# A change to a kernel

A Trainium2 kernel in Tile for eight cores. Each change is traced through the code before it is run; then its result is given, and at the end why.

## The inputs

From the reference program:

~~~python
D_MODEL = 1024
BATCH = 1
SEQ = 128
DEPTH = 2
DEC_BATCH = 1
DEC_SEQ = 128
PAST_LEN = 128
GRID_W = 64
N_MIXERS = 2
N_CONV_LAYERS = (DEPTH + 1) // 2
N_ATTN_LAYERS = DEPTH // 2
CONV_WIDTH = 31
CONV_PAD = CONV_WIDTH // 2
N_HEADS = 16
N_KV_HEADS = 4
HEAD_DIM = 64
GQA_GROUP = N_HEADS // N_KV_HEADS
ATTN_WIDTH = N_HEADS * HEAD_DIM
WINDOW = 128
BAND_BLOCK = WINDOW
ROPE_THETA = 10000.0
ROPE_PAIRS = HEAD_DIM // 4
N_EXPERTS = 64
N_EXPERT_GROUPS = 8
TOPK_GROUPS = 4
TOP_K = 8
D_EXPERT = 256
D_SHARED = 256
ROUTED_SCALE = 2.5
MOE_BLOCK = 128
NORM_EPS = 1e-6
N_ADA = 6
kernel_name = 'hybrid_conv_swa_moe_diffusion_step'
~~~

The reference program's inputs, by name, type and shape, before any split over the cores:

~~~text
x_prompt: bfloat16 [1, 128, 1024]
x_sample: bfloat16 [1, 128, 1024]
cache_k: bfloat16 [1, 1, 128, 4, 64]
cache_v: bfloat16 [1, 1, 128, 4, 64]
c: bfloat16 [1, 1024]
c_ctx: bfloat16 [1024]
ada_w: bfloat16 [2, 1024, 6144]
ada_b: bfloat16 [2, 6144]
norm_mix: bfloat16 [2, 1024]
norm_ffn: bfloat16 [2, 1024]
conv_w1: bfloat16 [1, 1024, 2048]
conv_b1: bfloat16 [1, 2048]
conv_dw: bfloat16 [1, 31, 1024]
conv_dw_b: bfloat16 [1, 1024]
conv_norm: bfloat16 [1, 1024]
conv_w2: bfloat16 [1, 1024, 1024]
conv_b2: bfloat16 [1, 1024]
attn_wqkv: bfloat16 [1, 1024, 1536]
attn_q_norm: bfloat16 [1, 64]
attn_k_norm: bfloat16 [1, 64]
attn_sink: bfloat16 [1, 16]
attn_wo: bfloat16 [1, 1024, 1024]
router_w: bfloat16 [2, 1024, 64]
router_bias: bfloat16 [2, 64]
exp_w_gate: bfloat16 [2, 64, 1024, 256]
exp_w_up: bfloat16 [2, 64, 1024, 256]
exp_w_down: bfloat16 [2, 64, 256, 1024]
sh_w_gate: bfloat16 [2, 1024, 256]
sh_w_up: bfloat16 [2, 1024, 256]
sh_w_down: bfloat16 [2, 256, 1024]
~~~

## The kernel

This version passes the check below. Lines that stand in the diff are not repeated here, as marked.

~~~python
import numpy as np
import concourse.bass as bass
from concourse import mybir
from concourse.kernels.custom_comms.mesh import tile_mesh_allgather_device, tile_mesh_alltoall_device
BF = mybir.dt.bfloat16
F32 = mybir.dt.float32
ACT = mybir.ActivationFunctionType
ALU = mybir.AluOpType
AX = mybir.AxisListType
M8 = ("core_a", "core_b", "hbm")
# ... lines 11 to 16 stand in the diff
        "ada_b": (None, M8),
        "conv_dw": (None, None, M8),
        "conv_dw_b": (None, M8),
        "cache_k": (None, None, None, ("core_a", "core_b"), None),
        "cache_v": (None, None, None, ("core_a", "core_b"), None),
        "attn_sink": (None, M8),
        "exp_w_gate": (None, M8, None, None),
        "exp_w_up": (None, M8, None, None),
        "exp_w_down": (None, M8, None, None),
        "sh_w_gate": (None, None, M8),
        "sh_w_up": (None, None, M8),
        "sh_w_down": (None, M8, None),
    }
def _rope_tables():
    inv = 10000.0 ** (-np.arange(16, dtype=np.float32) / np.float32(16))
    t = np.arange(128)
    row, col = (t // 64).astype(np.float32), (t % 64).astype(np.float32)
    out = np.zeros((128, 2, 64), np.float32)
    for i, pos in enumerate((row, col)):
        ang = pos[:, None] * inv[None, :].astype(np.float32)
        c, s = np.cos(ang), np.sin(ang)
        o = 32 * i
        out[:, 0, o:o + 16] = c
        out[:, 0, o + 16:o + 32] = c
        out[:, 1, o:o + 16] = -s
        out[:, 1, o + 16:o + 32] = s
    return out.reshape(128, 128)
class Loader:
    def __init__(self, tc, depth):
        self.tc, self.depth, self.sent = tc, depth, []
    def __call__(self, out, in_):
        d = self.tc.nc.sync.dma_start(out=out, in_=in_)
        if len(self.sent) >= self.depth:
            self.tc.add_manual_dep(
                d.ins, self.sent[-self.depth].ins.name,
                mybir.DependencyInfo(mybir.DependencyClass.Sync, mybir.DependencyReason.DATA),
                reason="load depth")
        self.sent.append(d)
# ... lines 55 to 60 stand in the diff
        tc.sbuf_pool(name="b2p", bufs=7) as b2p,
        tc.sbuf_pool(name="f4p", bufs=6) as f4p,
        tc.sbuf_pool(name="ew", bufs=8) as ewp,
# ... lines 64 to 73 stand in the diff
        def f4():
            return f4p.tile([128, 8, 129], F32, name="f4")
        def b2():
            return b2p.tile([128, 8, 128], BF, name="b2")
        def gather(out, in_):
            tile_mesh_allgather_device(tc, out, in_, "R p f -> S p R f", replica_groups=G)
        def kp(a):
            return a.rearrange("(k p) f -> p k f", p=128)
        def ew():
            return ewp.tile([128, 3, 2048], BF, name="ew")
        early = ew()[:].rearrange("p a b -> p (a b)")
# ... lines 85 to 120 stand in the diff
        def load_small(l):
            load(rw[l][:], kp(ins["router_w"][l]))
            load(shg[l][:, :, 0:32], kp(ins["sh_w_gate"][l]))
# ... lines 124 to 132 stand in the diff
                w = ew()
                for i, nm in enumerate(("exp_w_gate", "exp_w_up")):
                    d = w[:, i].rearrange("p (k f) -> p k f", k=8)
                    v = kp(ins[nm][l, e])
                    for q in range(2):
                        load(d[:, 4 * q:4 * q + 4], v[:, 4 * q:4 * q + 4])
                d = w[:, 2].rearrange("p (k f) -> p k f", k=2)
                v = kp(ins["exp_w_down"][l, e])
                for q in range(2):
# ... lines 142 to 156 stand in the diff
            load(kc[:, i], ins["cache_k"][0, 0, :, 0])
        load(vc[:], ins["cache_v"][0, 0, :, 0])
        nw = wk.tile([128, 3, 64], BF, name="nw")
        load(nw[:, 0], ins["attn_q_norm"][0].partition_broadcast(128))
        load(nw[:, 1], ins["attn_q_norm"][0].partition_broadcast(128))
        load(nw[:, 2], ins["attn_k_norm"][0].partition_broadcast(128))
        snk = wk.tile([128, 2], BF, name="snk")
        load(snk[:], ins["attn_sink"][0].partition_broadcast(128))
# ... lines 165 to 170 stand in the diff
                         pattern=[[-1, 128]], channel_multiplier=1)
        ident = cp.tile([128, 128], BF, name="ident")
        V.tensor_copy(ident[:], ident_f[:])
        one = cp.tile([128, 1], BF, name="one")
# ... lines 175 to 183 stand in the diff
        sc = cp.tile([128, 2, 16], BF, name="sc")
# ... lines 185 to 255 stand in the diff
            for s in range(2):
                for x in range(2):
                    for d in range(8):
                        T.matmul(ps[:, s], sh[:, x, d, s:s + 1].to_broadcast([128, 128]), w[:, d],
                                 start=(x == 0 and d == 0), stop=(x == 1 and d == 7))
            out = cp.tile([128, 2, n], F32, name=name)
# ... lines 262 to 288 stand in the diff
            t8 = t((128, 8), "t8")
# ... lines 290 to 303 stand in the diff
                for e in range(e4, e4 + 4):
# ... lines 305 to 348 stand in the diff
                V.tensor_tensor(hh[:], sg[:], uw[:], ALU.mult)
                return hh
            def down(e, hh):
                wd = experts[e][:, 2].rearrange("p (k f) -> p k f", k=2)
                for d in range(8):
                    for f in range(2):
                        T.matmul(acc[:, d], wd[:, f, 128 * d:128 * d + 128], hh[:, f], start=False,
# ... lines 356 to 367 stand in the diff
                sl = slice(2 * q, 2 * q + 2)
# ... lines 369 to 378 stand in the diff
            xsq = b2()
            xss = wk.tile([128, 1], F32, name=f"xss{s}")
            A_.activation(xsq[:].rearrange("p a b -> p (a b)"), xt[:, s], ACT.Square, accum_out=xss[:])
            y = f4()
            xp = bank((128, 8, 128), BF)
            for d in range(8):
# ... lines 385 to 487 stand in the diff
                    T.matmul(qp[:], src_[:, k], wq[:, k], start=(x == 0 and k == 0), stop=(x == 1 and k == 7))
            qkv = t((128, 256), "qkv")
# ... lines 490 to 503 stand in the diff
            if s == 0:
                V.tensor_tensor(h3(qkb[:, 0:192]), h3(qw[:]), ssb, ALU.mult)
            else:
                t1 = t((128, 192), "t1")
                t2 = t((128, 192), "t2")
                V.tensor_tensor(h3(t1[:]), h3(qw[:]), rope[:, 0].unsqueeze(1).to_broadcast([128, 3, 64]), ALU.mult)
                qs = qw[:].rearrange("p (h g two d) -> p h g two d", h=3, two=2, d=16)
                ts = t2[:].rearrange("p (h g two d) -> p h g two d", h=3, two=2, d=16)
                rs_ = rope[:, 1].rearrange("p (g two d) -> p g two d", two=2, d=16)
                for two in range(2):
                    for g_ in range(2):
                        V.tensor_tensor(ts[:, :, g_, two], qs[:, :, g_, 1 - two],
# ... lines 516 to 527 stand in the diff
            nm = t((128, 2), "nm")
            den = t((128, 2), "aden")
            es = t((128, 2), "es")
            p32 = f4()[:].rearrange("p a b -> p (a b)")[:, 0:2 * n].rearrange("p (a b) -> p a b", a=2)
            sp = [bank((128, n)) for hh in range(2)]
            for hh in range(2):
                rr = slice(64 * hh, 64 * hh + 64)
                T.matmul(sp[hh][:, 0:128], qkT[rr, 0], qkT[rr, 1], start=True, stop=True)
                if s == 1:
                    T.matmul(sp[hh][:, 128:256], qkT[rr, 0], kcT[rr], start=True, stop=True)
            for hh in range(2):
                V.tensor_reduce(mx[:, hh:hh + 1], sp[hh][:], AX.X, ALU.max)
            V.scalar_tensor_tensor(mx[:], mx[:], 0.125, snkf[:], ALU.mult, ALU.max)
# ... lines 541 to 550 stand in the diff
                for i in range(m):
# ... lines 552 to 557 stand in the diff
                T.matmul(op[rr], vb[:], pT[:, hh, 0], start=True, stop=(s == 0))
                if s == 1:
# ... lines 560 to 596 stand in the diff
~~~

## The check

Each version is built for the chip and then run in the instruction-level simulator with its race detector on. The run must end, and the outputs must be finite and agree with the reference within bounds. A version can fail by a data race, a semaphore race, a deadlock, NaN or inf, wrong values, a read of memory that it has not written, or a refusal by the build. The simulator fills memory that was never written with NaN and refuses most reads of bytes that still belong to an earlier tile. Tile gives a tile its slot at its first write; tiles of one tag take their slots in the order in which the code first writes them, while other ready work may be reordered; a deadlock over slots is found when the kernel is built.

## Change 1, to the kernel above

~~~diff
--- before.py
+++ after.py
@@ -11,6 +11,8 @@
 G = [list(range(8))]
 EPS = 1e-6
 NE = 8
+NPE = 21
+DEPTH = 4
 def input_shard_spec():
     return {
         "ada_w": (None, None, M8),
@@ -55,6 +57,7 @@
         return d
 def kernel(tc, ins, outs):
     nc = tc.nc
+    E = mybir.EngineType
     with (
         tc.sbuf_pool(name="const", bufs=1) as cp,
         tc.sbuf_pool(name="wk", bufs=1) as wk,
@@ -64,10 +67,11 @@
         tc.sbuf_pool(name="hp", bufs=3) as hp,
         tc.psum_pool(name="accp", bufs=2) as accp,
         tc.psum_pool(name="bank", bufs=4) as bankp,
+        tc.manual_schedule(engines={E.PE, E.DVE, E.Activation, E.Pool}),
     ):
         pid = nc.sync.partition_id()
         pidv = nc.vector.partition_id()
-        load = Loader(tc, 4)
+        load = Loader(tc, DEPTH)
         V, A_, P_, T = nc.vector, nc.scalar, nc.gpsimd, nc.tensor
         def bank(shape=(128, 512), dt=F32):
             return bankp.tile(list(shape), dt, name="bk")
@@ -85,36 +89,38 @@
         xt = early[:, 0:2048].rearrange("p (s f) -> p s f", s=2)
         dg = early[:, 2048:2048 + 31 * 128].rearrange("p (j f) -> p j f", j=31)
         r8 = lambda a: a.rearrange("(r c) -> r c", c=128)
-        va = wk.tile([64, 128], BF, name="va")
-        vb_ = wk.tile([64, 128], BF, name="vbb")
+        va = wk.tile([32, 128], BF, name="va")
+        vb_ = wk.tile([96, 128], BF, name="vbb")
         V.memset(va[:], 0.0)
         V.memset(vb_[:], 0.0)
         aw = [ew()[:].rearrange("p a b -> p (a b)").rearrange("p (k f) -> p k f", k=8) for l in range(2)]
         awv = [kp(ins["ada_w"][l]) for l in range(2)]
-        A_.dma_start(out=va[0:8], in_=r8(ins["c_ctx"][:]))
-        A_.dma_start(out=va[8:16], in_=r8(ins["c"][0]))
-        A_.dma_start(out=xt[:, 0], in_=ins["x_prompt"][0])
-        A_.dma_start(out=xt[:, 1], in_=ins["x_sample"][0])
-        P_.dma_start(out=va[48:60], in_=ins["ada_b"].rearrange("l (r c) -> (l r) c", c=128))
-        P_.dma_start(out=va[16:32], in_=ins["norm_mix"].rearrange("l (r c) -> (l r) c", c=128))
+        sy = nc.sync
+        for q in range(4):
+            sy.dma_start(out=aw[0][:, 2 * q:2 * q + 2], in_=awv[0][:, 2 * q:2 * q + 2])
+            if q == 0:
+                A_.dma_start(out=va[0:8], in_=r8(ins["c_ctx"][:]))
+                A_.dma_start(out=va[8:16], in_=r8(ins["c"][0]))
+                A_.dma_start(out=va[16:28], in_=ins["ada_b"].rearrange("l (r c) -> (l r) c", c=128))
+        sy.dma_start(out=xt[:, 0], in_=ins["x_prompt"][0])
+        sy.dma_start(out=xt[:, 1], in_=ins["x_sample"][0])
+        P_.dma_start(out=vb_[43:59], in_=ins["norm_mix"].rearrange("l (r c) -> (l r) c", c=128))
         b1 = ins["conv_b1"][0].rearrange("(h r c) -> h r c", h=2, c=128)
-        def load_ada(l):
-            for q in range(4):
-                load(aw[l][:, 2 * q:2 * q + 2], awv[l][:, 2 * q:2 * q + 2])
-        load_ada(0)
         w1 = wk.tile([128, 8, 2, 128], BF, name="w1")
         w1v = ins["conv_w1"][0].rearrange("(k p) (h c) -> p k h c", p=128, h=2)
         for h in range(2):
             load(w1[:, :, 1 - h], w1v[:, :, 1 - h, bass.ds(pid * 128, 128)])
-        load(va[32:48], ins["norm_ffn"].rearrange("l (r c) -> (l r) c", c=128))
-        load(vb_[0:31], ins["conv_dw"][0])
-        load(vb_[31:32], ins["conv_dw_b"][:, :])
-        load(vb_[32:40], r8(ins["conv_norm"][0]))
-        load(vb_[40:41], r8(ins["conv_b2"][0])[bass.ds(pid, 1)])
-        load(vb_[41:42], b1[0, bass.ds(pid, 1)])
-        load(vb_[42:43], b1[1, bass.ds(pid, 1)])
+        P_.dma_start(out=vb_[0:31], in_=ins["conv_dw"][0])
+        P_.dma_start(out=vb_[59:75], in_=ins["norm_ffn"].rearrange("l (r c) -> (l r) c", c=128))
+        P_.dma_start(out=vb_[32:40], in_=r8(ins["conv_norm"][0]))
+        sy.dma_start(out=vb_[31:32], in_=ins["conv_dw_b"][:, :])
+        sy.dma_start(out=vb_[40:41], in_=r8(ins["conv_b2"][0])[bass.ds(pid, 1)])
+        sy.dma_start(out=vb_[41:42], in_=b1[0, bass.ds(pid, 1)])
+        sy.dma_start(out=vb_[42:43], in_=b1[1, bass.ds(pid, 1)])
         w2 = wk.tile([128, 8, 128], BF, name="w2")
         load(w2[:], kp(ins["conv_w2"][0])[:, :, bass.ds(pid * 128, 128)])
+        for q in range(4):
+            load(aw[1][:, 2 * q:2 * q + 2], awv[1][:, 2 * q:2 * q + 2])
         rw = [wk.tile([128, 8, 64], BF, name=f"rw{l}") for l in range(2)]
         shg = [wk.tile([128, 8, 64], BF, name=f"shg{l}") for l in range(2)]
         shd = [wk.tile([64, 1024], BF, name=f"shd{l}") for l in range(2)]
@@ -124,9 +130,15 @@
             load(shg[l][:, :, 32:64], kp(ins["sh_w_up"][l]))
             load(shd[l][32:64], ins["sh_w_down"][l])
         load_small(0)
+        load_small(1)
         rb = wk.tile([128, 2, 64], BF, name="rb")
         load(rb[:], ins["router_bias"][:, :].partition_broadcast(128))
-        load_ada(1)
+        wq = wk.tile([128, 8, 256], BF, name="wq")
+        wqv = kp(ins["attn_wqkv"][0])
+        load(wq[:, :, 0:128], wqv[:, :, bass.ds(pid * 128, 128)])
+        kvh = pid // 2
+        load(wq[:, :, 128:192], wqv[:, :, bass.ds(kvh * 64 + 1024, 64)])
+        load(wq[:, :, 192:256], wqv[:, :, bass.ds(kvh * 64 + 1280, 64)])
         def load_experts(l):
             res = []
             for e in range(NE):
@@ -142,15 +154,8 @@
                     load(d[:, q], v[:, q])
                 res.append(w)
             return res
-        wq = wk.tile([128, 8, 256], BF, name="wq")
-        wqv = kp(ins["attn_wqkv"][0])
-        load(wq[:, :, 0:128], wqv[:, :, bass.ds(pid * 128, 128)])
-        kvh = pid // 2
-        load(wq[:, :, 128:192], wqv[:, :, bass.ds(kvh * 64 + 1024, 64)])
-        load(wq[:, :, 192:256], wqv[:, :, bass.ds(kvh * 64 + 1280, 64)])
         wo = wk.tile([128, 8, 128], BF, name="wo")
         load(wo[:], kp(ins["attn_wo"][0])[:, :, bass.ds(pid * 128, 128)])
-        load_small(1)
         kc = wk.tile([128, 2, 64], BF, name="kc")
         vc = wk.tile([128, 64], BF, name="vc")
         for i in range(2):
@@ -165,6 +170,7 @@
         rope_d = nc.inline_tensor(_rope_tables(), name="rope_tab")
         rope = wk.tile([128, 2, 64], F32, name="rope")
         load(rope[:].rearrange("p a b -> p (a b)"), rope_d[:, :])
+        ex0 = load_experts(0)
         ident_f = cp.tile([128, 128], F32, name="ident_f")
         P_.memset(ident_f[:], 0.0)
         P_.affine_select(out=ident_f[:], in_=ident_f[:], compare_op=ALU.not_equal, fill=1.0, base=0,
@@ -175,9 +181,14 @@
         V.memset(one[:], 1.0)
         mhalf = cp.tile([128, 1], F32, name="mhalf")
         V.memset(mhalf[:], -0.5)
-        vp = bank((128, 64), BF)
-        T.transpose(vp[:], va[:], ident[0:64, 0:64])
-        vec = cp.tile([128, 64], F32, name="vec")
+        upad = [wk.tile([128, 2, 158], BF, name=f"upad{s}") for s in range(2)]
+        uf = [wk.tile([128, 158], F32, name=f"uf{s}") for s in range(2)]
+        for s in range(2):
+            V.memset(upad[s][:], 0.0)
+            V.memset(uf[s][:], 0.0)
+        vp = bank((128, 32), BF)
+        T.transpose(vp[:], va[:], ident[0:32, 0:32])
+        vec = cp.tile([128, 32], F32, name="vec")
         V.tensor_copy(vec[:], vp[:])
         sc32 = cp.tile([128, 16], F32, name="sc32")
         A_.activation(sc32[:], vec[:, 0:16], ACT.Silu)
@@ -185,71 +196,76 @@
         V.tensor_copy(sc[:, 0], sc32[:])
         V.tensor_tensor(sc[:, 1], sc32[:], sc[:, 0], ALU.subtract)
         scv = sc[:].rearrange("p x (s k) -> p k x s", s=2)
-        def ada_part(l):
+        vec2 = cp.tile([128, 96], F32, name="vec2")
+        def ada_own(l):
             ps = bank((128, 6, 4))
-            for j in range(6):
-                for k in range(8):
+            for k in range(8):
+                for j in range(6):
                     T.matmul(ps[:, j].rearrange("p (x s) -> p x s", x=2), aw[l][:, k, 128 * j:128 * j + 128], scv[:, k],
-                             start=(k == 0), stop=(k == 7))
+                             start=(k == 0 and j == 0), stop=(k == 7), skip_group_check=True)
             own = wk.tile([128, 6, 2], F32, name=f"adao{l}")
             V.tensor_tensor(own[:], ps[:, :, 0:2],
-                            vec[:, 48 + 6 * l:54 + 6 * l].unsqueeze(2).to_broadcast([128, 6, 2]), ALU.add)
+                            vec[:, 16 + 6 * l:22 + 6 * l].unsqueeze(2).to_broadcast([128, 6, 2]), ALU.add)
             V.tensor_tensor(own[:], own[:], ps[:, :, 2:4], ALU.add)
             al = cp.tile([128, 8, 12], F32, name=f"ada{l}")
             gather(al[:], own[:].rearrange("p j s -> p (j s)"))
+            return al
+        def ada_use(l, al):
             av = al[:].rearrange("p r (j s) -> p (r j) s", s=2)
             A = []
             sh = []
-            for n, (shift, scale, gcol) in enumerate(((0, 1, 16 + 8 * l), (3, 4, 32 + 8 * l))):
+            for n, (shift, scale, gcol) in enumerate(((0, 1, 43 + 8 * l), (3, 4, 59 + 8 * l))):
                 a = cp.tile([128, 8, 2], F32, name=f"A{l}{n}")
                 V.scalar_tensor_tensor(a[:], av[:, 8 * scale:8 * scale + 8], 1.0,
-                                       vec[:, gcol:gcol + 8].unsqueeze(2).to_broadcast([128, 8, 2]), ALU.add, ALU.mult)
+                                       vec2[:, gcol:gcol + 8].unsqueeze(2).to_broadcast([128, 8, 2]), ALU.add, ALU.mult)
                 A.append(a)
                 st = cp.tile([128, 2, 8, 2], BF, name=f"sh{l}{n}")
-                s_ = av[:, 8 * shift:8 * shift + 8]
-                V.tensor_copy(st[:, 0], s_)
-                V.tensor_tensor(st[:, 1], s_, st[:, 0], ALU.subtract)
                 sh.append(st)
             mine = cp.tile([128, 6, 1, 2], F32, name=f"mine{l}")
-            V.tensor_copy(mine[:], av.rearrange("p (i r) s -> p i r s", r=8)[:, :, bass.ds(pidv, 1)])
-            return av, mine[:, :, 0], A, sh
-        def rstd_of(s, ssum):
+            def rest():
+                for n, shift in enumerate((0, 3)):
+                    s_ = av[:, 8 * shift:8 * shift + 8]
+                    V.tensor_copy(sh[n][:, 0], s_)
+                    V.tensor_tensor(sh[n][:, 1], s_, sh[n][:, 0], ALU.subtract)
+                V.tensor_copy(mine[:], av.rearrange("p (i r) s -> p i r s", r=8)[:, :, bass.ds(pidv, 1)])
+            return (av, mine[:, :, 0], A, sh), rest
+        def rstd_r(s, ssum):
             r = wk.tile([128, 1], F32, name=f"rstd{s}")
             V.tensor_scalar(r[:], ssum, 1.0 / 1024.0, EPS, ALU.mult, ALU.add)
             P_.tensor_tensor(r[:], r[:], mhalf[:], ALU.pow)
+            return r
+        def gathered_r(s, full):
+            ssum = wk.tile([128, 1], F32, name=f"ssum{s}")
+            V.tensor_reduce(ssum[:], full[:, :, 128], AX.X, ALU.add)
+            return rstd_r(s, ssum[:])
+        def r_bcast(s, r):
             ps = bank((128, 128))
             T.matmul(ps[:], r[:].to_broadcast([128, 128]), ident_f[:], start=True, stop=True)
             rs = wk.tile([128, 128], F32, name=f"rs{s}")
             A_.copy(rs[:], ps[:])
-            return r, rs
-        def gathered_rstd(s, full):
-            ssum = wk.tile([128, 1], F32, name=f"ssum{s}")
-            V.tensor_reduce(ssum[:], full[:, :, 128], AX.X, ALU.add)
-            return rstd_of(s, ssum[:])
-        def exchange(s, own, sq_in=None, sq_bias=None):
+            return rs
+        def exchange(s, own):
             sq = wk.tile([128, 128], BF, name=f"sqo{s}")
-            if sq_bias is None:
-                A_.square(sq[:], own[:, 0:128])
-            else:
-                A_.activation(sq[:], sq_in, ACT.Square, bias=sq_bias)
+            A_.square(sq[:], own[:, 0:128])
+            yield 0.6
             ps = bank((128, 1))
             T.matmul(ps[:], sq[:], one[:], start=True, stop=True)
             V.tensor_copy(own[:, 128:129], ps[:])
             full = f4()
             gather(full[:], own[:])
             return full
-        def scale_A(s, full, A):
-            ya = f4()
+        def scale_split(s, full, A):
+            ya, hi, lo = f4(), b2(), b2()
             for q in range(4):
                 sl = slice(2 * q, 2 * q + 2)
                 V.tensor_tensor(ya[:, sl, 0:128], full[:, sl, 0:128], A[:, sl, s:s + 1].to_broadcast([128, 2, 128]), ALU.mult)
-            return ya
-        def split(src):
-            hi, lo = b2(), b2()
-            for q in range(4):
+                A_.copy(hi[:, sl], ya[:, sl, 0:128])
+                if q < 2:
+                    P_.tensor_tensor(lo[:, sl], ya[:, sl, 0:128], hi[:, sl], ALU.subtract)
+                yield 0
+            for q in range(2, 4):
                 sl = slice(2 * q, 2 * q + 2)
-                A_.copy(hi[:, sl], src[:, sl, 0:128])
-                V.tensor_tensor(lo[:, sl], src[:, sl, 0:128], hi[:, sl], ALU.subtract)
+                V.tensor_tensor(lo[:, sl], ya[:, sl, 0:128], hi[:, sl], ALU.subtract)
             return hi, lo
         def bcast_shift(sh, w, n, name):
             ps = bank((128, 2, n))
@@ -262,27 +278,53 @@
             V.tensor_copy(out[:], ps[:])
             return out
         rwf = [wk.tile([128, 8, 64], F32, name=f"rwf{l}") for l in range(2)]
-        def router(l, s, ya, r, shrw):
+        def moe_pre(l, s, ada, full, shrw):
+            av, mine, A, sh = ada
             def t(shape, name):
                 return wk.tile(list(shape), F32, name=f"{name}{s}")
+            r = gathered_r(s, full)
+            ya = f4()
+            for q in range(4):
+                sl = slice(2 * q, 2 * q + 2)
+                V.tensor_tensor(ya[:, sl, 0:128], full[:, sl, 0:128], A[1][:, sl, s:s + 1].to_broadcast([128, 2, 128]), ALU.mult)
+            yield 0.8
+            rs = r_bcast(s, r)
+            yield 0.4
             lg = bank((128, 64))
             for d in range(8):
                 T.matmul(lg[:], ya[:, d, 0:128], rwf[l][:, d], start=(d == 0), stop=(d == 7))
             th = t((128, 64), "th")
             V.scalar_tensor_tensor(th[:], lg[:], r[:], shrw[:, s], ALU.mult, ALU.add)
             A_.activation(th[:], th[:], ACT.Tanh, scale=0.5)
+            yield 0
+            h = b2()
+            yr = f4()
+            def hpart(qs):
+                for q in qs:
+                    sl = slice(2 * q, 2 * q + 2)
+                    V.tensor_mul(yr[:, sl, 0:128], ya[:, sl, 0:128], rs[:].unsqueeze(1).to_broadcast([128, 2, 128]))
+                    for d in range(2 * q, 2 * q + 2):
+                        A_.activation(h[:, d], yr[:, d, 0:128], ACT.Identity, bias=av[:, 24 + d, s:s + 1])
+            hpart((0,))
             scr = t((128, 64), "scr")
             V.tensor_scalar(scr[:], th[:], 0.5, 0.5, ALU.mult, ALU.add)
             ch = t((128, 64), "ch")
             V.tensor_tensor(ch[:], scr[:], rb[:, l], ALU.add)
+            yield 0
+            hpart((1,))
             m8 = t((128, 8, 8), "m8")
             chg = ch[:].rearrange("p (g e) -> p g e", e=8)
             for q in range(8):
                 V.max(m8[:, q], chg[:, q])
+            yield 0
+            hpart((2,))
             gs = t((128, 8), "gs")
             V.tensor_tensor(gs[:], m8[:, :, 0], m8[:, :, 1], ALU.add)
+            yield 0
+            hpart((3,))
             g8 = t((128, 8), "g8")
             V.max(g8[:], gs[:])
+            yield 0
             gm = t((128, 8), "gm")
             V.tensor_scalar(gm[:], gs[:], g8[:, 3:4], -1e30, ALU.is_lt, ALU.mult)
             V.tensor_tensor(chg, chg, gm[:].unsqueeze(2).to_broadcast([128, 8, 8]), ALU.add)
@@ -290,14 +332,17 @@
             W = t((128, 64), "W")
             den = t((128, 1), "den")
             V.max(t8[:], ch[:])
+            yield 0
             V.scalar_tensor_tensor(W[:], ch[:], t8[:, 7:8], scr[:], ALU.is_ge, ALU.mult, accum_out=den[:])
             rd = t((128, 1), "rd")
             V.reciprocal(rd[:], den[:])
+            yield 0
             wo_ = t((128, 8), "wown")
-            V.tensor_scalar(wo_[:], W[:, bass.ds(pidv * 8, 8)], rd[:], 2.5, ALU.mult, ALU.mult)
+            V.tensor_scalar(wo_[:], W[:, bass.ds(pidv * 8, 8)], rd[:], 1.25, ALU.mult, ALU.mult)
             whl = wk.tile([128, 2, 8], BF, name=f"whl{s}")
             V.tensor_copy(whl[:, 0], wo_[:])
             V.tensor_tensor(whl[:, 1], wo_[:], whl[:, 0], ALU.subtract)
+            yield 1.0
             wb = f4()
             for e4 in range(0, 8, 4):
                 bp = bank((128, 4, 128))
@@ -305,44 +350,36 @@
                     for x in range(2):
                         T.matmul(bp[:, e - e4], whl[:, x, e:e + 1].to_broadcast([128, 128]), ident[:], start=(x == 0), stop=(x == 1))
                 A_.copy(wb[:, e4:e4 + 4, 0:128], bp[:])
-            return wb
-        def moe_pre(l, s, ada, full, shrw):
-            av, mine, A, sh = ada
-            r, rs = gathered_rstd(s, full)
-            ya = scale_A(s, full, A[1])
-            wb = router(l, s, ya, r, shrw)
-            h = b2()
-            for q in range(4):
-                sl = slice(2 * q, 2 * q + 2)
-                V.tensor_mul(ya[:, sl, 0:128], ya[:, sl, 0:128], rs[:].unsqueeze(1).to_broadcast([128, 2, 128]))
-                if q % 2:
-                    V.tensor_tensor(h[:, sl], ya[:, sl, 0:128], av[:, 24 + 2 * q:26 + 2 * q, s:s + 1].to_broadcast([128, 2, 128]), ALU.add)
-                else:
-                    for d in range(2 * q, 2 * q + 2):
-                        A_.activation(h[:, d], ya[:, d, 0:128], ACT.Identity, bias=av[:, 24 + d, s:s + 1])
+            yield 0
             return h, wb
-        def moe_dense(l, s, h, wb, experts):
+        def moe_dense(l, s, h, wb, experts, accs):
             acc = accp.tile([128, 8, 128], F32, name="acc")
+            accs.append(acc)
             sp = bank((64, 128))
             for d in range(8):
                 T.matmul(sp[:], shg[l][:, d], h[:, d], start=(d == 0), stop=(d == 7))
-            sh_s = wk.tile([64, 128], F32, name=f"sh_s{s}")
-            A_.activation(sh_s[32:64], sp[0:32], ACT.Silu)
+            sh_s = wk.tile([64, 2, 128], F32, name=f"sh_s{s}")
+            A_.activation(sh_s[32:64, 0], sp[0:32], ACT.Tanh, scale=0.5)
+            A_.mul(sh_s[32:64, 1], sp[0:32], 0.5)
             sh_h = wk.tile([64, 128], BF, name=f"sh_h{s}")
-            V.tensor_tensor(sh_h[32:64], sp[32:64], sh_s[32:64], ALU.mult)
-            for d in range(8):
-                T.matmul(acc[:, d], shd[l][32:64, 128 * d:128 * d + 128], sh_h[32:64], start=(d % 4 == 0), stop=False,
-                         skip_group_check=True)
-            def gate_up(e):
-                w = experts[e]
+            V.scalar_tensor_tensor(sh_s[32:64, 0], sh_s[32:64, 0], 1.0, sh_s[32:64, 1], ALU.add, ALU.mult)
+            V.tensor_tensor(sh_h[32:64], sp[32:64], sh_s[32:64, 0], ALU.mult)
+            yield
+            def gate(e):
                 gu = bank((128, 4, 128))
-                for i in range(2):
-                    ww = w[:, i].rearrange("p (k f) -> p k f", k=8)
-                    for f in range(2):
-                        for k in range(8):
-                            T.matmul(gu[:, 2 * i + f], ww[:, k, 128 * f:128 * f + 128], h[:, k], start=(k == 0), stop=(k == 7))
+                ww = experts[e][:, 0].rearrange("p (k f) -> p k f", k=8)
+                for f in range(2):
+                    for k in range(8):
+                        T.matmul(gu[:, f], ww[:, k, 128 * f:128 * f + 128], h[:, k], start=(k == 0), stop=(k == 7))
                 sg = hp.tile([128, 2, 128], F32, name="sg")
-                A_.activation(sg[:], gu[:, 0:2], ACT.Silu)
+                A_.activation(sg[:], gu[:, 0:2], ACT.Tanh, scale=0.5)
+                return gu, sg
+            def up(e, gu, sg):
+                ww = experts[e][:, 1].rearrange("p (k f) -> p k f", k=8)
+                for f in range(2):
+                    for k in range(8):
+                        T.matmul(gu[:, 2 + f], ww[:, k, 128 * f:128 * f + 128], h[:, k], start=(k == 0), stop=(k == 7))
+                V.scalar_tensor_tensor(sg[:], sg[:], 1.0, gu[:, 0:2], ALU.add, ALU.mult)
                 uw = hp.tile([128, 2, 128], F32, name="uw")
                 V.tensor_tensor(uw[:], gu[:, 2:4], wb[:, e:e + 1, 0:128].to_broadcast([128, 2, 128]), ALU.mult)
                 hh = hp.tile([128, 2, 128], BF, name="hh")
@@ -356,12 +393,20 @@
                                  stop=(e == NE - 1 and f == 1), skip_group_check=True)
             prev = None
             for e in range(NE):
-                hh = gate_up(e)
+                gu, sg = gate(e)
+                yield
+                hh = up(e, gu, sg)
+                if e == 0:
+                    for d in range(8):
+                        T.matmul(acc[:, d], shd[l][32:64, 128 * d:128 * d + 128], sh_h[32:64], start=(d % 4 == 0), stop=False,
+                                 skip_group_check=True)
+                yield
                 if prev is not None:
                     down(e - 1, prev)
+                    yield
                 prev = hh
             down(NE - 1, prev)
-            return acc
+            yield
         def moe_post(s, acc, mine, own):
             pt = b2()
             for q in range(4):
@@ -369,10 +414,12 @@
                 (A_.copy if q % 2 else V.tensor_copy)(pt[:, sl], acc[:, sl])
             rx = b2()
             tile_mesh_alltoall_device(tc, rx[:], pt[:], replica_groups=G)
+            yield 5.5
             rp = bank((128, 128))
             for q in range(8):
                 T.matmul(rp[:], ident[:], rx[:, q], start=(q == 0), stop=(q == 7))
             V.scalar_tensor_tensor(own[:, 0:128], rp[:], mine[:, 5, s:s + 1], own[:, 0:128], ALU.mult, ALU.add)
+        al0 = ada_own(0)
         own = [cp.tile([128, 129], F32, name=f"own{s}") for s in range(2)]
         y0, rr0 = [], []
         for s in range(2):
@@ -385,103 +432,124 @@
                 T.transpose(xp[:, d], xt[:, s, 128 * d:128 * d + 128], ident[:])
             V.tensor_copy(y[:, 0:4, 0:128], xp[:, 0:4])
             A_.copy(y[:, 4:8, 0:128], xp[:, 4:8])
-            rr0.append(rstd_of(s, xss[:]))
+            rr0.append(rstd_r(s, xss[:]))
             y0.append(y)
-        ada0 = ada_part(0)
+        vp2 = bank((128, 96), BF)
+        T.transpose(vp2[:], vb_[:], ident[0:96, 0:96])
+        V.tensor_copy(vec2[:], vp2[:])
+        rs0 = [r_bcast(s, rr0[s]) for s in range(2)]
+        for j in range(NPE):
+            if j % 3 == 2:
+                A_.activation(dg[:, j], ident[:], ACT.Copy, scale=vec2[:, j:j + 1])
+            else:
+                V.tensor_scalar(dg[:, j], ident[:], vec2[:, j:j + 1], None, ALU.mult)
+        ada0, rest0 = ada_use(0, al0)
         av0, mine0, A0, sh0 = ada0
-        vp2 = bank((128, 64), BF)
-        T.transpose(vp2[:], vb_[:], ident[0:64, 0:64])
-        vec2 = cp.tile([128, 64], F32, name="vec2")
-        V.tensor_copy(vec2[:], vp2[:])
-        for s in range(2):
-            V.tensor_copy(own[s][:, 0:128].unsqueeze(1), y0[s][:, bass.ds(pidv, 1), 0:128])
-        hl = [None, None]
-        bp = bank((128, 2, 4))
-        for half in range(2):
-            for k in range(8):
-                T.matmul(bp[:, half].rearrange("p (x s) -> p x s", x=2), w1[:, k, half], sh0[0][:, :, k],
-                         start=(k == 0), stop=(k == 7))
         cb = wk.tile([128, 2, 2], F32, name="cb")
-        upad = [wk.tile([128, 2, 158], BF, name=f"upad{s}") for s in range(2)]
-        for s in range(2):
-            P_.memset(upad[s][:], 0.0)
-        dwas = []
-        for s in range(2):
-            r, rs = rr0[s]
-            hi, lo = split(scale_A(s, y0[s], A0[0]))
-            if s == 0:
-                V.tensor_tensor(cb[:], bp[:, :, 0:2], vec2[:, 41:43].unsqueeze(2).to_broadcast([128, 2, 2]), ALU.add)
-                V.tensor_tensor(cb[:], cb[:], bp[:, :, 2:4], ALU.add)
-                V.tensor_scalar(cb[:, 1], cb[:, 1], 0.5, None, ALU.mult)
-            up_ = bank((128, 2, 128))
-            for half in (1, 0):
-                for x, src_ in enumerate((hi, lo)):
-                    for k in range(8):
-                        T.matmul(up_[:, half], w1[:, k, half], src_[:, k], start=(x == 0 and k == 0), stop=(x == 1 and k == 7))
-            gt = wk.tile([128, 2, 128], F32, name=f"gt{s}")
-            V.tensor_tensor(gt[:, 1], up_[:, 1], rs[:], ALU.mult)
-            A_.activation(gt[:, 1], gt[:, 1], ACT.Tanh, bias=cb[:, 1, s:s + 1], scale=0.5)
-            V.tensor_tensor(gt[:, 0], up_[:, 0], rs[:], ALU.mult)
-            V.tensor_scalar(gt[:, 1], gt[:, 1], 0.5, 0.5, ALU.mult, ALU.add)
-            V.scalar_tensor_tensor(gt[:, 0], gt[:, 0], cb[:, 0, s:s + 1], gt[:, 1], ALU.add, ALU.mult)
-            V.tensor_copy(upad[s][:, 0, 15:143], gt[:, 0])
-            V.tensor_tensor(upad[s][:, 1, 15:143], gt[:, 0], upad[s][:, 0, 15:143], ALU.subtract)
-            if s == 0:
-                for j in range(31):
-                    if j % 3 == 2:
-                        A_.activation(dg[:, j], ident[:], ACT.Copy, scale=vec2[:, j:j + 1])
-                    else:
-                        V.tensor_scalar(dg[:, j], ident[:], vec2[:, j:j + 1], None, ALU.mult)
-            cps = bank((128, 128))
-            for x in range(2):
-                for j in range(31):
-                    T.matmul(cps[:], dg[:, j], upad[s][:, x, j:j + 128], start=(x == 0 and j == 0), stop=(x == 1 and j == 30))
-            dwo = wk.tile([128, 129], F32, name=f"dwo{s}")
-            V.tensor_scalar(dwo[:, 0:128], cps[:], vec2[:, 31:32], None, ALU.add)
-            dwas.append(exchange(s, dwo, cps[:], vec2[:, 31:32]))
         def mix_residual(s, mine, mp):
             V.scalar_tensor_tensor(own[s][:, 0:128], mp[:], mine[:, 2, s:s + 1], own[s][:, 0:128], ALU.mult, ALU.add)
         gb = wk.tile([128, 2], F32, name="gb")
-        V.tensor_scalar(gb[:], mine0[:, 2], vec2[:, 40:41], None, ALU.mult)
-        fulls = []
-        for s in range(2):
-            dwa = dwas[s]
-            r, rs = gathered_rstd(s, dwa)
-            V.tensor_scalar(own[s][:, 0:128], own[s][:, 0:128], gb[:, s:s + 1], None, ALU.add)
-            sv = f4()
+        side = {}
+        def conv_layer(s):
+            hi, lo = yield from scale_split(s, y0[s], A0[0])
+            yield 0
+            up_ = [bank((128, 128)) for half in range(2)]
+            def part(src_, x, half, ks):
+                for k in ks:
+                    T.matmul(up_[half][:], w1[:, k, half], src_[:, k], start=(x == 0 and k == 0), stop=(x == 1 and k == 7))
+            part(hi, 0, 1, range(8))
+            part(hi, 0, 0, range(8))
+            part(lo, 1, 1, range(8))
+            part(lo, 1, 0, range(8))
+            if s == 0:
+                rest0()
+                bp = bank((128, 2, 4))
+                for half in range(2):
+                    for k in range(8):
+                        T.matmul(bp[:, half].rearrange("p (x s) -> p x s", x=2), w1[:, k, half], sh0[0][:, :, k],
+                                 start=(k == 0), stop=(k == 7))
+                V.tensor_tensor(cb[:], bp[:, :, 0:2], vec2[:, 41:43].unsqueeze(2).to_broadcast([128, 2, 2]), ALU.add)
+                V.tensor_tensor(cb[:], cb[:], bp[:, :, 2:4], ALU.add)
+                V.tensor_scalar(cb[:], cb[:], 0.5, None, ALU.mult)
+            yield 0
+            gt = wk.tile([128, 2, 128], F32, name=f"gt{s}")
+            V.tensor_tensor(gt[:, 1], up_[1][:], rs0[s][:], ALU.mult)
+            A_.activation(gt[:, 1], gt[:, 1], ACT.Tanh, bias=cb[:, 1, s:s + 1], scale=0.5)
+            V.scalar_tensor_tensor(gt[:, 0], up_[0][:], 0.5, rs0[s][:], ALU.mult, ALU.mult)
+            V.tensor_scalar(gt[:, 0], gt[:, 0], cb[:, 0, s:s + 1], None, ALU.add)
+            yield 0
+            u = uf[s][:, 15:143]
+            V.scalar_tensor_tensor(u, gt[:, 1], 1.0, gt[:, 0], ALU.add, ALU.mult)
+            V.tensor_copy(upad[s][:, 0, 15:143], u)
+            V.tensor_tensor(upad[s][:, 1, 15:143], u, upad[s][:, 0, 15:143], ALU.subtract)
+            cps = bank((128, 128))
+            for x in range(2):
+                for j in range(NPE):
+                    T.matmul(cps[:], dg[:, j], upad[s][:, x, j:j + 128], start=(x == 0 and j == 0), stop=(x == 1 and j == NPE - 1))
+            yield 0
+            dwo = wk.tile([128, 129], F32, name=f"dwo{s}")
+            dc = wk.tile([128, 128], F32, name=f"dc{s}")
+            V.tensor_scalar(dc[:], uf[s][:, NPE:NPE + 128], vec2[:, NPE:NPE + 1], vec2[:, 31:32], ALU.mult, ALU.add)
+            for j in range(NPE + 1, 31):
+                V.scalar_tensor_tensor(dc[:], uf[s][:, j:j + 128], vec2[:, j:j + 1], dc[:], ALU.mult, ALU.add)
+            V.tensor_tensor(dwo[:, 0:128], cps[:], dc[:], ALU.add)
+            yield 0
+            dwa = yield from exchange(s, dwo)
+            if s == 1:
+                V.tensor_scalar(gb[:], mine0[:, 2], vec2[:, 40:41], None, ALU.mult)
+                for s_ in range(2):
+                    V.tensor_scalar(own[s_][:, 0:128], own[s_][:, 0:128], gb[:, s_:s_ + 1], None, ALU.add)
+                side["al1"] = ada_own(1)
+                for l in range(2):
+                    (A_.copy if l else V.tensor_copy)(rwf[l][:], rw[l][:])
+                side["shrw0"] = bcast_shift(sh0[1], rw[0], 64, "shrw0")
+            yield 0
+            r = gathered_r(s, dwa)
+            yield 0
+            rs = r_bcast(s, r)
+            yield 0
+            sv, hi, lo = f4(), b2(), b2()
             for q in range(4):
                 sl = slice(2 * q, 2 * q + 2)
                 V.tensor_mul(sv[:, sl, 0:128], dwa[:, sl, 0:128], rs[:].unsqueeze(1).to_broadcast([128, 2, 128]))
                 for d in range(2 * q, 2 * q + 2):
                     A_.activation(sv[:, d, 0:128], sv[:, d, 0:128], ACT.Silu, scale=vec2[:, 32 + d:33 + d])
-            hi, lo = split(sv)
+                yield 0
+                (A_.copy if q % 2 else V.tensor_copy)(hi[:, sl], sv[:, sl, 0:128])
+                (P_ if q % 2 == 0 else V).tensor_tensor(lo[:, sl], sv[:, sl, 0:128], hi[:, sl], ALU.subtract)
+            yield 0
             mp = bank((128, 128))
             for x, src_ in enumerate((hi, lo)):
                 for k in range(8):
                     T.matmul(mp[:], w2[:, k], src_[:, k], start=(x == 0 and k == 0), stop=(x == 1 and k == 7))
+            yield 0
             mix_residual(s, mine0, mp)
-            fulls.append(exchange(s, own[s]))
-        ex0 = load_experts(0)
-        for l in range(2):
-            P_.tensor_copy(rwf[l][:], rw[l][:])
-        shrw0 = bcast_shift(sh0[1], rw[0], 64, "shrw0")
-        pre = [moe_pre(0, s, ada0, fulls[s], shrw0) for s in range(2)]
-        ada1 = ada_part(1)
-        av1, mine1, A1, sh1 = ada1
-        shq = bcast_shift(sh1[0], wq, 256, "shq")
-        shrw1 = bcast_shift(sh1[1], rw[1], 64, "shrw1")
-        snkf = wk.tile([128, 2], F32, name="snkf")
-        V.tensor_copy(snkf[:], snk[:])
-        kcT = wk.tile([128, 128], F32, name="kcT")
-        tc_ = bank((128, 128), BF)
-        T.transpose(tc_[:], kc[:].rearrange("p a d -> p (a d)"), ident[:])
-        V.tensor_copy(kcT[:], tc_[:])
-        nwf = nw[:].rearrange("p h d -> p (h d)")
+            full = yield from exchange(s, own[s])
+            if s == 1:
+                ada1, rest1 = ada_use(1, side["al1"])
+                rest1()
+                side["ada1"] = ada1
+                side["shq"] = bcast_shift(ada1[3][0], wq, 256, "shq")
+                side["shrw1"] = bcast_shift(ada1[3][1], rw[1], 64, "shrw1")
+                snkf = wk.tile([128, 2], F32, name="snkf")
+                V.tensor_copy(snkf[:], snk[:])
+                kcT = wk.tile([128, 128], F32, name="kcT")
+                tc_ = bank((128, 128), BF)
+                T.transpose(tc_[:], kc[:].rearrange("p a d -> p (a d)"), ident[:])
+                V.tensor_copy(kcT[:], tc_[:])
+                side["snkf"], side["kcT"] = snkf, kcT
+            yield 0
+            return (yield from moe_pre(0, s, ada0, full, side["shrw0"]))
         def attention(s, full):
+            mine1, A1, shq, snkf, kcT = side["ada1"][1], side["ada1"][2], side["shq"], side["snkf"], side["kcT"]
+            nwf = nw[:].rearrange("p h d -> p (h d)")
             def t(shape, name, dt=F32):
-                return wk.tile(list(shape), dt, name=f"{name}{s}")
-            r, rs = gathered_rstd(s, full)
-            hi, lo = split(scale_A(s, full, A1[0]))
+                big = {"pb": [128, 2, 256], "pT": [128, 2, 2, 128], "oo": [128, 256]}.get(name, list(shape))
+                ap = wk.tile(big, dt, name=f"at_{name}")
+                return ap[tuple(slice(0, d) for d in shape)]
+            r = gathered_r(s, full)
+            hi, lo = yield from scale_split(s, full, A1[0])
+            yield 0.8
             qp = bank((128, 256))
             for x, src_ in enumerate((hi, lo)):
                 for k in range(8):
@@ -490,14 +558,14 @@
             V.scalar_tensor_tensor(qkv[:], qp[:], r[:], shq[:, s], ALU.mult, ALU.add)
             sq = t((128, 192), "asq")
             A_.square(sq[:], qkv[:, 0:192])
+            qw = t((128, 192), "qw")
+            V.tensor_tensor(qw[:], qkv[:, 0:192], nwf, ALU.mult)
             ss = t((128, 3), "ass")
             V.tensor_reduce(ss[:], sq[:].rearrange("p (h d) -> p h d", h=3), AX.X, ALU.add)
             V.tensor_scalar(ss[:], ss[:], 1.0 / 64.0, EPS, ALU.mult, ALU.add)
             P_.tensor_tensor(ss[:], ss[:], mhalf[:].to_broadcast([128, 3]), ALU.pow)
             vb = t((128, 64), "vb", BF)
-            V.tensor_copy(vb[:], qkv[:, 192:256])
-            qw = t((128, 192), "qw")
-            V.tensor_tensor(qw[:], qkv[:, 0:192], nwf, ALU.mult)
+            A_.copy(vb[:], qkv[:, 192:256])
             qkb = t((128, 256), "qkb")
             ssb = ss[:].unsqueeze(2).to_broadcast([128, 3, 64])
             h3 = lambda a: a.rearrange("p (h d) -> p h d", h=3)
@@ -516,12 +584,14 @@
                                         rs_[:, g_, two].unsqueeze(1).to_broadcast([128, 3, 16]), ALU.mult)
                 V.tensor_tensor(t1[:], t1[:], t2[:], ALU.add)
                 V.tensor_tensor(h3(qkb[:, 0:192]), h3(t1[:]), ssb, ALU.mult)
-            V.tensor_copy(qkb[:, 192:256], qkb[:, 128:192])
+            A_.copy(qkb[:, 192:256], qkb[:, 128:192])
+            yield 3.5
             qkT = t((128, 2, 128), "qkT")
             tp = bank((128, 2, 128))
             for i in range(2):
                 T.transpose(tp[:, i], qkb[:, 128 * i:128 * i + 128], ident_f[:])
             V.tensor_copy(qkT[:], tp[:])
+            yield 0.7
             n = 128 * (s + 1)
             pb = t((128, 2, n), "pb", BF)
             mx = t((128, 2), "mx")
@@ -541,10 +611,12 @@
             V.tensor_scalar(nm[:], mx[:], -1.0, None, ALU.mult)
             for hh in range(2):
                 A_.activation(p32[:, hh], sp[hh][:], ACT.Exp, bias=nm[:, hh:hh + 1], scale=0.125, accum_out=den[:, hh:hh + 1])
+            for hh in range(2):
                 A_.activation(es[:, hh:hh + 1], snkf[:, hh:hh + 1], ACT.Exp, bias=nm[:, hh:hh + 1])
             V.tensor_tensor(es[:], es[:], den[:], ALU.add)
             V.reciprocal(es[:], es[:])
             V.tensor_tensor(pb[:], p32, es[:].unsqueeze(2).to_broadcast([128, 2, n]), ALU.mult)
+            yield 4.0
             m = s + 1
             pT_ps = bank((128, 2, m, 128), BF)
             for hh in range(2):
@@ -552,6 +624,7 @@
                     T.transpose(pT_ps[:, hh, i], pb[:, hh, 128 * i:128 * i + 128], ident[:])
             pT = t((128, 2, m, 128), "pT", BF)
             V.tensor_copy(pT[:], pT_ps[:])
+            yield 0.7
             op = bank((128, 128))
             for hh in range(2):
                 rr = slice(64 * hh, 64 * hh + 64)
@@ -560,37 +633,71 @@
                     T.matmul(op[rr], vc[:], pT[:, hh, 1], start=False, stop=True)
             w = 256 if s == 0 else 128
             oo = t((128, w), "oo", BF)
+            if s == 0:
+                A_.copy(oo[:, 128:192], qkb[:, 128:192])
+                A_.copy(oo[:, 192:256], vb[:])
             V.tensor_copy(oo[:, 0:128], op[:])
-            if s == 0:
-                P_.tensor_copy(oo[:, 128:192], qkb[:, 128:192])
-                P_.tensor_copy(oo[:, 192:256], vb[:])
             oa = t((128, 8, w), "oa", BF) if s == 0 else b2()
             gather(oa[:], oo[:])
+            yield 4.5
             if s == 0:
-                nc.sync.dma_start(out=outs[2][0, 0], in_=oa[:, 0:8:2, 128:192])
-                nc.sync.dma_start(out=outs[3][0, 0], in_=oa[:, 0:8:2, 192:256])
+                side["oa"] = oa
             mp = bank((128, 128))
             for k in range(8):
                 T.matmul(mp[:], wo[:, k], oa[:, k, 0:128], start=(k == 0), stop=(k == 7))
             mix_residual(s, mine1, mp)
-            return exchange(s, own[s])
-        def output(s):
+            return (yield from exchange(s, own[s]))
+        def chain(s, acc):
+            yield from moe_post(s, acc, mine0, own[s])
+            full = yield from exchange(s, own[s])
+            yield 4.5
+            full = yield from attention(s, full)
+            yield 4.5
+            return (yield from moe_pre(1, s, side["ada1"], full, side["shrw1"]))
+        def final(s, acc):
+            yield from moe_post(s, acc, side["ada1"][1], own[s])
+            yield 0.5
             tp = bank((128, 128))
             T.transpose(tp[:], own[s][:, 0:128], ident_f[:])
             ob = wk.tile([128, 128], BF, name=f"ob{s}")
             V.tensor_copy(ob[:], tp[:])
             oall = b2()
             gather(oall[:], ob[:])
-            (nc.sync if s else nc.scalar).dma_start(out=outs[s][0], in_=oall[:].rearrange("p r f -> p (r f)"))
-        pre1 = []
-        for s in range(2):
-            acc = moe_dense(0, s, *pre[s], ex0)
-            moe_post(s, acc, mine0, own[s])
-            full = exchange(s, own[s])
-            full = attention(s, full)
-            pre1.append(moe_pre(1, s, ada1, full, shrw1))
+            nc.sync.dma_start(out=outs[s][0], in_=oall[:].rearrange("p r f -> p (r f)"))
+        def pair(a, b):
+            res, live = [None, None], [a, b]
+            while live[0] or live[1]:
+                for i in range(2):
+                    if live[i]:
+                        try:
+                            next(live[i])
+                        except StopIteration as ex:
+                            res[i], live[i] = ex.value, None
+            return res
+        def drain(gen):
+            for _ in gen:
+                pass
+        def overlap(main, filler, unit=0.85):
+            budget = 0.0
+            while True:
+                try:
+                    budget += next(main) or 0.0
+                except StopIteration as ex:
+                    drain(filler)
+                    return ex.value
+                while budget >= unit:
+                    budget -= unit
+                    next(filler, None)
+                budget = max(budget, 0.0)
+        pre0 = pair(conv_layer(0), conv_layer(1))
+        acc0, acc1 = [], []
+        drain(moe_dense(0, 0, *pre0[0], ex0, acc0))
+        pre1 = [None, None]
+        pre1[0] = overlap(chain(0, acc0[0]), moe_dense(0, 1, *pre0[1], ex0, acc0))
         ex1 = load_experts(1)
-        for s in range(2):
-            acc = moe_dense(1, s, *pre1[s], ex1)
-            moe_post(s, acc, mine1, own[s])
-            output(s)
+        pre1[1] = overlap(chain(1, acc0[1]), moe_dense(1, 0, *pre1[0], ex1, acc1))
+        overlap(final(0, acc1[0]), moe_dense(1, 1, *pre1[1], ex1, acc1))
+        oa = side["oa"]
+        nc.sync.dma_start(out=outs[2][0, 0], in_=oa[:, 0:8:2, 128:192])
+        nc.sync.dma_start(out=outs[3][0, 0], in_=oa[:, 0:8:2, 192:256])
+        drain(final(1, acc1[1]))
~~~

### Trace

1. Hunks in order.
- Constants `NPE = 21`, `DEPTH = 4`; `tc.manual_schedule` fixes the order of PE, DVE, Activation and Pool; `Loader` keeps depth 4.
- `va` becomes 32 rows, `vb_` 96 rows; start-up loads move between queues and rows.
- `aw[1]`, `wq`, `load_small(1)` and `load_experts(0)` move, touching tag `ew` (8 slots).
- `upad`, `uf` and their memsets are added; `vp` and `vec` shrink to 32 columns; `vec2` has 96.
- `ada_part` splits into `ada_own` and `ada_use`; rstd helpers are split; `exchange` and `scale_split` become generators.
- `router` merges into `moe_pre`; Silu becomes Tanh; `moe_dense` is staged, with tags `bk`, `acc`, `sg`.
- The start-up and conv section is rewritten as `conv_layer`, touching `own`, `y0`, `dg`, `cb`, `gb`.
- Attention becomes a generator with shared `at_` tiles; `chain`, `final`, `pair`, `overlap` drive it all.

2. Do the vector rows agree with their columns? `va[16:28]` holds `ada_b`: 768 values per layer on a core is 6 rows, so 12 rows, read at `vec[:, 16 + 6 * l:22 + 6 * l]`, giving 16..21 and 22..27. Rows 28..31 come from `V.memset(va[:], 0.0)`. In `vb_`: 0..30 taps, 31 bias, 32..39 norm, 40 b2, 41 and 42 b1, 43..58 `norm_mix`, 59..74 `norm_ffn`. The gcol values are 43 and 51, 59 and 67. Every column has its writer, and 75..95 are zeros from the memset.

3. Does the new accumulation in `ada_own` lose sums? The first matmul is k=0, j=0 with `start=(k == 0 and j == 0)`. The Trainium skill's PSUM page says `first_mm` clears the written bits of the whole bank in the written quadrants, so j=1..5 at k=0 find clear bits and overwrite their own four columns. At k=3 all bits are set and all six add; k=7 ends. The columns are disjoint, so the sums are right.

4. Do the slots of `ew` lock? `early`, `aw[0]` and `aw[1]` take three, ex0[0..4] take five. ex0[5] needs a release: `aw[0]` ends with `ada_own(0)`, `early` with the conv taps, `aw[1]` with `ada_own(1)` in `conv_layer(1)`. None of these reads an expert weight, and the loads of `aw[1]` and `wq` are written before ex0. No cycle shows in the printed lines.

5. Do the four banks of `bk` lock under the fixed order? In `pair`, conv 0 takes two `up_` banks and then `bp`; conv 1 takes two more. The fifth tile needs either `bp`, read by the `cb` ops written before it, or conv 0's `up_`, read by the `gt` ops of the next trip. Those DVE ops wait for conv 0's matmuls and `rs0`. They do not wait for conv 1's matmuls, so progress continues. Later, one `cps`, one exchange bank and one `mp` per chain is within four.

6. For tag `f4` (6 slots): `y0` twice and `ya` twice make four, and all are free after the splits. Then two `dwa`, two `sv`; then in `moe_pre` two `full`, two `ya`, two `yr` make six, and `full` is last read by the `ya` products before `wb` is first written. Tag `b2` (7): hi and lo for two chains make four, then two `h`. These counts close.

7. Is the arithmetic of the tanh form consistent? `sg` becomes (tanh(g/2)+1)·g, which is twice silu, and the weight is 1.25 in place of 2.5. The shared part uses `A_.mul(..., 0.5)`, so it is exactly silu. In conv, `cb` is halved throughout, `gt[:, 0]` is 0.5·up·rs plus half the bias, and `u` is (tanh+1) times it. That equals the former sigmoid product. Taps 0..20 run on PE and 21..30 on DVE from `uf`, whose borders are zero by `V.memset(uf[s][:], 0.0)`.

8. Who writes the residual `own[s][:, 0:128]` before its first read? The tiles are made by `own = [cp.tile([128, 129], F32, name=f"own{s}") for s in range(2)]`. The old code filled them by `V.tensor_copy(own[s][:, 0:128].unsqueeze(1), y0[s][:, bass.ds(pidv, 1), 0:128])`. That line carries a minus, together with its `for s in range(2):`.

9. Is there a replacement under that name? The start-up loop, printed and in the diff, writes `xsq`, `xss`, `y`, `rr0` only. After it come `vp2`, `vec2`, `rs0`, `dg`, `ada_use`, `cb`, `gb`. `ada_use` and `rest` write `a`, `st` and `mine`. `conv_layer(s)` up to its first exchange writes `ya`, `hi`, `lo`, `up_`, `bp`, `cb`, `gt`, `uf`, `upad`, `cps`, `dc`, `dwo`; that exchange receives `dwo`, not `own`. The remaining added uses of `pidv` are `mine` and `W`. No line copies `y0` into `own`, and the region from old line 385 stands wholly in the diff.

10. The first access is therefore in `conv_layer(1)`, under `if s == 1:`: `V.tensor_scalar(own[s_][:, 0:128], own[s_][:, 0:128], gb[:, s_:s_ + 1], None, ALU.add)`. For s_=0 it reads 128 columns that nothing wrote, adds `gb` and stores the result; for s_=1 likewise. It is certain on every schedule, because there is no writer to be early or late. Downstream, `mix_residual` adds to those bytes, `exchange(s, own[s])` squares and gathers them, and every later norm and output takes them in. As the pool `const` has one buffer per name and `own0` and `own1` are each made once, the bytes are fresh, so they would hold the NaN fill.

11. Remaining places, briefly. `attention` slices shared `at_` tiles, and its pT slice is written before it is read; `oa` for s=0 lives in `wk` until the output DMAs. `acc0[1]` is appended when the filler first runs, and `drain(filler)` guarantees that before `chain(1, acc0[1])`. The per-core slot of acc 1,0 waits for `moe_post` of chain 0, which precedes it.

12. Weighing: slots, banks, rows and scaling close. The deleted fill of `own` leaves the add of `gb` reading memory that was never written, and that comes before any output. Non-finite values would be its consequence, so the NaN class is the nearest alternative; the read itself is met first. The forecast is a failure by a read of unwritten memory.

Verdict before the run: it reads memory that it has not written, or goes out of bounds (chance of passing: 4 in 100).

### Result

The version read memory that it had not written, or went out of bounds.

~~~text
concourse.bass_interp.WorkerFailure: Worker process crashed during simulation: 1 (exit code 1), 2 (exit code 1), 3 (exit code 1), 4 (exit code 1), 5 (exit code 1), 6 (exit code 1), 7 (exit code 1), 8 (exit code 1)
Worker 1 raised RuntimeError: Attempt to read data for sbuf tensor own0_339 (id: 51) accessed memory that's uninitialized
(The other workers' errors are in this exception's `raised`, and on stderr.)
~~~

## Trying a fix

Step 10 found this fault: the message's `own0_339` is the tile named `own0`, first read by the `gb` add at `s_ = 0`. Workers 1 to 8 all crashed, as all run that line. The patch restores the deleted fill for `own0` and `own1`.

~~~diff
--- before.py
+++ after.py
@@ -446,4 +446,6 @@
         ada0, rest0 = ada_use(0, al0)
         av0, mine0, A0, sh0 = ada0
+        for s in range(2):
+            V.tensor_copy(own[s][:, 0:128].unsqueeze(1), y0[s][:, bass.ds(pidv, 1), 0:128])
         cb = wk.tile([128, 2, 2], F32, name="cb")
         def mix_residual(s, mine, mp):
~~~

Both copies stand before `pair` starts the conv chains, so the `gb` add reads written columns. They read `y0` after its transposes and add no tile; `y0` stays live until `scale_split` anyway. The vector queue gains two instructions that wait only for work already written. The remaining risk is a second fault behind the crash: a race, a slot deadlock that only waits expose, or a value outside the bounds in the rewritten halves. Chance of passing: 90 in 100.

The patched version passed the check.

The pass confirms that the missing fill was the only fault the check meets; the patched version was not run on a chip. The patch cures it with data and gives up nothing the change set out to do. The start-up loop, after `y0.append(y)`, would serve too. The message shows that workers 1 to 8 all crashed; that the other seven crashed at that line is an inference, as only worker 1's error is printed. The try was wrong to leave open "a slot deadlock that only waits expose" behind the crash: a deadlock over slots is found when the kernel is built, and the failing version had passed its build. The two added copies could have brought such a deadlock only into the build of the patched version.

## Why change 1 failed

The deciding rule is the check's refusal to read memory that the version has not written. Before the change, the `V.tensor_copy` from `y0` filled both residual tiles before their first in-place update.

A chip would be harmed too (not run): by the code, the residual would start from leftover SBUF contents instead of the input.

The trace in hindsight. Steps 8 to 10 decided it, and their finding holds.

Step 6 is false in "hi and lo for two chains make four, then two `h`": `b2` also serves two `xsq`, and `sv` takes another four `hi`/`lo`, so ten tiles precede the two `h`. Its closing of the seven slots was therefore incomplete. The last sentence of step 5 falls short in the same way: between `cps` and `mp`, `r_bcast`, `ada_own(1)` and `bcast_shift` also take tiles of `bk`, which its count leaves out.

Step 9 is false in "writes `xsq`, `xss`, `y`, `rr0` only": the loop also writes `xp`. The finding is unaffected. Step 1 is false in that `upad` and its memset "are added": they stood in the old conv section, and the change moves them and puts the memset on the vector engine in place of Pool. Only `uf` and its memset are new.

The deciding region is printed in the diff, so the finding rested on no guess. The failing run had passed the build, so it already showed no deadlock over slots; it left races and values open, and the patched version, which keeps those lines, settles them for the simulator.

To carry over. When a change rewrites or moves a section, take each deleted line that writes a tile which is still read, and find the writer that replaces it before the first read. An update in place counts as a read.
